# A change to a kernel

A Trainium2 kernel in Tile. Each change is traced through the code before it is run; then its result is given, and at the end why.

## The inputs

From the reference program:

~~~python
D_MODEL = 1024
BATCH = 1
SEQ = 1024
DEPTH = 1
N_META = 16
MLA_HEADS = 8
Q_LORA = 768
KV_LORA = 256
QK_NOPE = 128
QK_ROPE = 64
V_HEAD = 128
ROPE_THETA = 10000.0
Q_BLOCK = 128
NEG_INF = -1e30
SSD_INNER = 2 * D_MODEL
SSD_HEAD_DIM = 64
SSD_HEADS = SSD_INNER // SSD_HEAD_DIM
SSD_GROUPS = 4
SSD_HEADS_PER_GROUP = SSD_HEADS // SSD_GROUPS
SSD_STATE = 128
SSD_CONV = 4
SSD_CONV_DIM = SSD_INNER + 2 * SSD_GROUPS * SSD_STATE
CHUNK = 128
DT_MIN = 0.001
DT_MAX = 0.1
D_FF = 2816
FFN_CONV = 3
LN_EPS = 1e-5
RMS_EPS = 1e-6
DEEPNORM_ALPHA = (2 * DEPTH) ** 0.25
DEEPNORM_BETA = (8 * DEPTH) ** -0.25
IN_SIZES = (Q_LORA, KV_LORA, QK_ROPE, SSD_INNER, SSD_CONV_DIM, SSD_HEADS, D_MODEL, D_MODEL)
IN_COLS = sum(IN_SIZES)
kernel_name = "hybrid_mla_ssd_gated_deepnorm"
_first_inputs = setup_inputs
_narrow_inputs = setup_inputs
~~~

The reference program's inputs, by name, type and shape:

~~~text
x: float32 [1, 1024, 1024]
meta_tokens: float32 [16, 1024]
emb_ln_g: float32 [1024]
emb_ln_b: float32 [1024]
w_in: float32 [1, 1024, 8288]
q_norm_g: float32 [1, 768]
w_q_b: float32 [1, 768, 1536]
kv_norm_g: float32 [1, 256]
w_kv_b: float32 [1, 256, 2048]
w_o_attn: float32 [1, 1024, 1024]
ssd_conv_w: float32 [1, 4, 3072]
ssd_conv_b: float32 [1, 3072]
dt_bias: float32 [1, 32]
a_log: float32 [1, 32]
d_skip: float32 [1, 32]
ssd_norm_g: float32 [1, 2048]
w_o_ssd: float32 [1, 2048, 1024]
w_out: float32 [1, 1024, 1024]
ln1_g: float32 [1, 1024]
ln1_b: float32 [1, 1024]
w_up: float32 [1, 1024, 5632]
ffn_conv_w: float32 [1, 3, 5632]
ffn_conv_b: float32 [1, 5632]
w_down: float32 [1, 2816, 1024]
ln2_g: float32 [1, 1024]
ln2_b: float32 [1, 1024]
~~~

## The kernel

This version passes the check below. Parts that the changes do not touch are left out, as marked.

~~~python
from contextlib import ExitStack
import numpy as np
import concourse.bass as bass
import concourse.tile as tile
from concourse import mybir
from concourse._compat import with_exitstack
F32 = mybir.dt.float32
F32R = mybir.dt.float32r
I32 = mybir.dt.int32
AF = mybir.ActivationFunctionType
ALU = mybir.AluOpType
AX = mybir.AxisListType
P = 128
D = 1024
NMETA = 16
SEQ = 1024
T = NMETA + SEQ
KT = D // P
Q_LORA, KV_LORA, ROPE = 768, 256, 64
HEADS = 8
SSD_INNER, GROUPS, STATE, SHEADS = 2048, 4, 128, 32
DFF = 2816
NFF = DFF // P
LN_EPS, RMS_EPS = 1e-5, 1e-6
ALPHA = 2.0 ** 0.25
SCALE = (128 + 64) ** -0.5
NEG = -1e30
C0 = (0, 348, 696)
C1 = (348, 696, 1040)
E0 = (0, 344, 692)
NEED = 14
OUT0 = NMETA
S = 116
NSC = 9
QT = []
# ... lines 36 to 41 left out
O_Q, O_KV, O_PE = 0, 768, 1024
O_Z = 1088
O_X = O_Z + SSD_INNER
O_B = O_X + SSD_INNER
O_C = O_B + GROUPS * STATE
O_DT = O_C + GROUPS * STATE
O_GA = O_DT + SHEADS
O_GS = O_GA + D
B_Q, B_KV, B_DT = 0, 6, 8
B_B, B_C, B_X, B_Z, B_GA, B_GS = 9, 13, 17, 33, 49, 57
N_WIN = 65
_VC = {}
_n = 0
for _name, _w in (("emb_g", 8), ("emb_b", 8), ("q_g", 6), ("kv_g", 2), ("cw", 96), ("cb", 24),
                  ("sg", 16), ("dsk", 16), ("ln1_g", 8), ("ln1_b", 8), ("fw", 132), ("fb", 44),
                  ("dtb", 1), ("alog", 1)):
    _VC[_name] = _n
    _n += _w
NVC = _n
_CC = {}
_n = 0
for _name, _w in (("ident", 128), ("smask", 116), ("rot", 128), ("dup", 128), ("duprot", 128),
                  ("amask", 116)):
    _CC[_name] = _n
    _n += _w
NCC = _n
NCC1 = _CC["rot"]
FF_PARTS = ((0, 4), (4, 8), (8, 12), (12, 16), (16, 20), (20, 22))
G_ATT = 3
G_C = 4
G_D = 3
WPRIO = (35, 400)
FHEAD = 1
XPRIO = None
LATB = 7
EVD = 4
GSI = ((1,),(1,),(1,),(1,))
DCUT = ((0, 256), (256, 512), (512, 768), (768, 1024))
MAGIC = float(0x5F3759DF)
LOG1P = [1.0 / (2 * k + 1) for k in range(9)]
@with_exitstack
def tile_hybrid(ctx: ExitStack, tc: tile.TileContext, x, vecs, consts, cos, sin, win, wqb, wk, wv,
                woa, wos, wout, wup, wdn, wdl, ln2, out, dbg=None, stop=None):
    nc = tc.nc
    PS = bass.MemoryType.PSUM
    cp = ctx.enter_context(tc.tile_pool(name="const", bufs=1))
    wp = ctx.enter_context(tc.tile_pool(name="w", bufs=2))
    psum = {}
    def cut_psum(g):
        if psum:
            psum["s"].close()
        psum["s"] = ctx.enter_context(ExitStack())
        for k, b in (("g", g), ("c", 8 - g)):
            psum[k] = psum["s"].enter_context(tc.tile_pool(name=f"ps{k}", bufs=b, space=PS, reuse_waits="tile"))
    wprio = [WPRIO[0]]
    cut_psum(3)
    sm = ctx.enter_context(tc.tile_pool(name="sm", bufs=3))
    dr = ctx.enter_context(tc.tile_pool(name="dr", bufs=1, space=bass.MemoryType.DRAM))
    def dump(name, ap):
        if dbg is not None and name in dbg:
            nc.sync.dma_start(dbg[name], ap)
    V = cp.tile([P, NVC], F32, name="V")
    K = cp.tile([P, NCC1], F32, name="K")
    nc.scalar.dma_start(K, consts[:, :NCC1])
    nc.scalar.dma_start(V, vecs)
    ident = K[:, _CC["ident"]:_CC["ident"] + P]
    smask = K[:S, _CC["smask"]:_CC["smask"] + S]
    def vec(name, i=0, rows=P):
        return V[:rows, _VC[name] + i:_VC[name] + i + 1]
    ones = cp.tile([P, P], F32, name="ones")
    nc.vector.memset(ones, 1.0)
    hv = {}
    for nm in ("dsk", "sg"):
        hv[nm] = cp.tile([P, 16], F32, name=f"half_{nm}")
        nc.vector.tensor_scalar(hv[nm], V[:, _VC[nm]:_VC[nm] + 16], 0.5, None, ALU.mult)
    def f32(ap):
        return ap.bitcast(F32)
    def load_w(src, kt, ncol=P, wq=wp):
        with tc.high_priority(wprio[0]):
            raw = wp.tile([P, KT * P], F32, name="wraw", tag="wraw", bufs=2)
            nc.sync.dma_start(raw[:, :kt * ncol], src)
            per = 512 // ncol
            parts = -(-kt // per)
            per = -(-kt // parts)
            res = []
            for k0 in range(0, kt, per):
                n = min(per, kt - k0)
                h = wq.tile([P, 512], F32R, name="wh", tag="wh", bufs=4)
                l = wq.tile([P, 512], F32R, name="wl", tag="wl", bufs=4)
                r = raw[:, k0 * ncol:(k0 + n) * ncol]
                nc.scalar.copy(h[:, :n * ncol], r)
                nc.vector.tensor_sub(l[:, :n * ncol], r, f32(h[:, :n * ncol]))
                for j in range(n):
                    res.append((h[:, j * ncol:(j + 1) * ncol], l[:, j * ncol:(j + 1) * ncol]))
        return res
    def mm3(ps, lhs, rhs):
        n = len(lhs)
        for k in range(n):
            (ah, al), (bh, bl) = lhs[k], rhs[k]
            nc.tensor.matmul(ps, ah, bh, start=(k == 0), stop=False)
            nc.tensor.matmul(ps, al, bh, start=False, stop=False)
            nc.tensor.matmul(ps, ah, bl, start=False, stop=(k == n - 1))
    def gtile():
        return psum["g"].tile([P, 512], F32, name="g", tag="g")
    def ctile():
        return psum["c"].tile([P, 512], F32, name="c", tag="c")
    def split(H, L, src):
        nc.scalar.copy(H, src)
        nc.vector.tensor_sub(L, src, f32(H))
    def inv_root(ss, n, scale, eps):
# ... lines 152 to 156 left out
        v, r, t = (sm.tile([P, 4], F32, name=nm, tag=nm) for nm in ("iv", "ir", "it"))
# ... lines 158 to 161 left out
        for _ in range(3):
# ... lines 163 to 173 left out
    def rsqrt(r, v, t):
        nc.scalar.activation(r, v, AF.Ln)
        nc.scalar.activation(r, r, AF.Exp, scale=-0.5)
        nc.vector.tensor_mul(t, r, r)
        nc.vector.tensor_mul(t, t, v)
        nc.vector.tensor_scalar(t, t, -0.5, 1.5, ALU.mult, ALU.add)
        nc.vector.tensor_mul(r, r, t)
    def rsqrt_col(r, var, eps, v, t, w):
        nc.vector.tensor_scalar(v[:w], var, eps, None, ALU.add)
        nc.vector.tensor_scalar(r[:w].bitcast(I32), v[:w].bitcast(I32), -0.5, MAGIC, ALU.mult, ALU.add)
        nc.vector.tensor_scalar(v[:w], v[:w], -0.5, None, ALU.mult)
        for _ in range(3):
            nc.vector.scalar_tensor_tensor(t[:w], r[:w], r[:w], v[:w], ALU.mult, ALU.mult)
            nc.vector.scalar_tensor_tensor(r[:w], t[:w], 1.5, r[:w], ALU.add, ALU.mult)
    def pool(name, bufs, side=None):
        return tc.tile_pool(name=name, bufs=bufs, side=side, reuse_waits="tile")
    def dtile(name, shape):
        return dr.tile(shape, F32, name=name)
    h_d = [[dtile(f"h_d{k}_{c}", [P, 352]) for c in range(3)] for k in range(KT)]
    o_d = [dtile(f"o_d{k}", [P, T]) for k in range(HEADS - 2)]
# ... lines 194 to 197 left out
    kr_d = dtile("kr_d", [64, T])
    dt_d = dtile("dt_d", [64, T])
    cs_d = dtile("cs_d", [64, 3 * 348])
    sp = ctx.enter_context(tc.tile_pool(name="ssdc", bufs=1))
    tok = sp.tile([S, NSC, 64], F32, name="tok")
    def lo(c):
        return max(C0[c], NEED)
    h = [[None] * 3 for _ in range(KT)]
    def hs(c, t0, t1):
        return [tuple(a[:, t0 - E0[c]:t1 - E0[c]] for a in h[k][c]) for k in range(KT)]
# ... lines 208 to 215 left out
    for c in range(3):
# ... lines 217 to 219 left out
        for t0 in starts:
            xt = pa.tile([P, D], F32, name="xt", tag="xt", bufs=9)
            with tc.high_priority(XPRIO if c == 0 else None):
                nc.sync.dma_start(xt, x[t0:t0 + P])
            st = pa.tile([P, 2, 6], F32, name="st", tag="st")
            mv = pa.tile([P, 2], F32, name="mv", tag="mv", bufs=4)
            rs, ve, nw = (pa.tile([P, 1], F32, name=nm, tag=nm, bufs=4) for nm in ("rs", "ve", "nw"))
# ... lines 227 to 233 left out
        for f in range(KT):
# ... lines 235 to 237 left out
            H = py1.tile([P, 352], F32R, name="h", tag="h")
            L = py1.tile([P, 352], F32R, name="h", tag="h")
            t = p1.tile([P, 352], F32, name="ht", tag="lat", bufs=LATB)
# ... lines 241 to 249 left out
    def xtile(dt=F32R):
        return px.tile([P, 352], dt, name="a", tag="a")
# ... lines 252 to 255 left out
    def square_sum(ss, c, src, n):
        if ss[c] is None:
            ss[c] = p1.tile([P, 348], F32, name="lss", tag="lss", bufs=6)
            nc.scalar.activation(ss[c][:, :n], src, AF.Square)
        else:
            sq = p1.tile([P, 348], F32, name="lsq", tag="lsq", bufs=2)
            nc.scalar.activation(sq[:, :n], src, AF.Square)
            nc.vector.tensor_add(ss[c][:, :n], ss[c][:, :n], sq[:, :n])
    def rms_factor(r, ss, n, width):
        ps = ctile()
        nc.tensor.matmul(ps[:, :n], ones, ss[:, :n], start=True, stop=True)
        v = p1.tile([P, 348], F32, name="lv", tag="lv", bufs=1)
        nc.vector.tensor_scalar(v[:, :n], ps[:, :n], 1.0 / width, RMS_EPS, ALU.mult, ALU.add)
        rsqrt(r, v[:, :n], ss[:, :n])
    kvlat = [[None] * 3 for _ in range(2)]
    qlat = [[None] * 3 for _ in range(6)]
    kss, qss = [None] * 3, [None] * 3
    raw = {}
    def kv_latent(m, c, W):
        n = C1[c] - C0[c]
        ps = gtile()
        mm3(ps[:, :n], W, hs(c, C0[c], C1[c]))
        q = p1.tile([P, 352], F32, name="lat", tag="lat", bufs=LATB)
        nc.scalar.copy(q[:, :n], ps[:, :n])
        square_sum(kss, c, q[:, :n], n)
        raw[m, c] = q
    def kv_norm(c):
        n = C1[c] - C0[c]
        r = inv_root(kss[c], n, 1.0 / KV_LORA, RMS_EPS)
        for m in range(2):
            q = raw[m, c]
            nc.vector.scalar_tensor_tensor(q[:, :n], q[:, :n], vec("kv_g", m), r, ALU.mult, ALU.mult)
            H, L = xtile(), xtile()
            split(H[:, :n], L[:, :n], q[:, :n])
            kvlat[m][c] = (H, L)
    def dt_keys(c, W):
        n = C1[c] - C0[c]
        ps = gtile()
        mm3(ps[:, :n], W, hs(c, C0[c], C1[c]))
        k = p1.tile([P, 348], F32, name="kr", tag="kr", bufs=1)
        nc.scalar.copy(k[64:, :n], ps[64:, :n])
        nc.scalar.activation(k[:64, :n], ps[:64, :n], AF.Identity, bias=vec("dtb", 0, 64))
        nc.sync.dma_start(kr_d[:, C0[c]:C1[c]], k[64:, :n])
        nc.sync.dma_start(dt_d[:, C0[c]:C1[c]], k[:64, :n])
    def q_latent(m, c, W):
        n = C1[c] - lo(c)
        ps = gtile()
        mm3(ps[:, :n], W, hs(c, lo(c), C1[c]))
        H, L = xtile(), xtile()
        nc.scalar.activation(H[:, :n], ps[:, :n], AF.Copy, scale=vec("q_g", m))
        nc.vector.scalar_tensor_tensor(L[:, :n], ps[:, :n], vec("q_g", m), f32(H[:, :n]), ALU.mult, ALU.subtract)
        square_sum(qss, c, ps[:, :n], n)
        qlat[m][c] = (H, L)
    W = [load_w(win[b], KT, wq=q) for b, q in ((B_KV, wp), (B_KV + 1, wp), (B_DT, pw), (B_Q, pw))]
# ... lines 310 to 315 left out
    for m in range(1, 6):
        W = load_w(win[B_Q + m], KT, wq=pw if m % 2 else wp)
        for c in range(3):
            q_latent(m, c, W)
    qn_r = pq.tile([P, T], F32, name="qn_r")
# ... lines 321 to 327 left out
    p2 = eB.enter_context(pool("B2", 1))
    p2r = eB.enter_context(pool("rope", 1))
    K1 = p2r.tile([P, NCC - NCC1], F32, name="K1")
    nc.sync.dma_start(K1, consts[:, NCC1:])
    rotm, dupm, duprot, amask = (K1[a:b, _CC[nm] - NCC1:_CC[nm] - NCC1 + w] for nm, a, b, w in
                                 (("rot", 0, P, P), ("dup", 0, 64, P), ("duprot", 0, 64, P), ("amask", 0, S, S)))
    cost = p2r.tile([P, T], F32, name="cost")
    sint = p2r.tile([P, T], F32, name="sint")
    nc.sync.dma_start(cost, cos)
    nc.sync.dma_start(sint, sin)
    oh = [[None] * 3 for _ in range(HEADS)]
    ot6 = []
    def projected(name, W, lat, kt, lo_, bufs, factor=None):
        res = []
        for c in range(3):
            n = C1[c] - lo_(c)
            ps = gtile()
            mm3(ps[:, :n], W, [tuple(a[:, :n] for a in lat[k][c]) for k in range(kt)])
            H = p2.tile([P, 348], F32R, name=name, tag=name, bufs=bufs)
            L = p2.tile([P, 348], F32R, name=name, tag=name, bufs=bufs)
            src = ps[:, :n]
            if factor is not None:
                t = p2.tile([P, 348], F32, name="rt", tag="rt", bufs=2)
                nc.vector.tensor_mul(t[:, :n], src, factor[:, lo_(c):C1[c]])
                src = t[:, :n]
            split(H[:, :n], L[:, :n], src)
            res.append((H, L))
        return res
    for pr in range(HEADS // 2):
        W = load_w(wqb[HEADS + pr], 6)
        qst = [[], []]
        for c in range(3):
# ... lines 360 to 363 left out
            qr = p2.tile([P, 348], F32, name="qr", tag="qr", bufs=2)
            nc.vector.tensor_mul(qr[:, :n], ps[:, :n], qn_r[:, sl])
            rp = ctile()
            nc.tensor.matmul(rp[:, :n], rotm, qr[:, :n], start=True, stop=True)
            t = p2.tile([P, 348], F32, name="rt", tag="rt", bufs=2)
            nc.vector.tensor_mul(qr[:, :n], qr[:, :n], cost[:, sl])
            nc.vector.tensor_mul(t[:, :n], rp[:, :n], sint[:, sl])
            nc.vector.tensor_add(qr[:, :n], qr[:, :n], t[:, :n])
            for hh in range(2):
                st = p2.tile([P, 348], F32R, name="qst", tag="qst", bufs=8)
# ... lines 374 to 377 left out
        if pr == 0:
            kph = p2.tile([P, T], F32R, name="kph")
            kpl = p2.tile([P, T], F32R, name="kpl")
            for c in range(3):
                n = C1[c] - C0[c]
                sl = slice(C0[c], C1[c])
                k = p2.tile([64, 348], F32, name="krl", tag="qr", bufs=2)
                nc.sync.dma_start(k[:, :n], kr_d[:, sl])
                k1, k2 = ctile(), ctile()
                nc.tensor.matmul(k1[:, :n], dupm, k[:, :n], start=True, stop=True)
                nc.tensor.matmul(k2[:, :n], duprot, k[:, :n], start=True, stop=True)
                t = p2.tile([P, 348], F32, name="rt", tag="rt", bufs=2)
                t2 = p2.tile([P, 348], F32, name="rt", tag="rt", bufs=2)
                nc.vector.tensor_mul(t[:, :n], k1[:, :n], cost[:, sl])
                nc.vector.tensor_mul(t2[:, :n], k2[:, :n], sint[:, sl])
                nc.vector.tensor_add(t[:, :n], t[:, :n], t2[:, :n])
                split(kph[:, sl], kpl[:, sl], t[:, :n])
        W = load_w(wv[pr], 2, 256)
        vt = []
        for j in range(NSC):
# ... lines 398 to 401 left out
            v = p2.tile([S, 256], F32, name="v", tag="v", bufs=15)
            nc.scalar.copy(v[:w], ps[:w, :256])
            vt.append(v)
        for hh in range(2):
            hd = 2 * pr + hh
            kn = projected("kn", load_w(wk[hd], 2), kvlat, 2, lambda c: C0[c], 8)
            qn = projected("qn", load_w(wqb[hd], 6), qlat, 6, lo, 10, qn_r)
            if hd == HEADS - 1:
                for k in [HEADS - 2, *range(HEADS - 2)]:
                    for c in range(3):
                        n = C1[c] - lo(c)
                        if k == HEADS - 2:
                            of = ot6[c]
                        else:
                            of = p2.tile([P, 348], F32, name="of", tag="of", bufs=6)
                            nc.sync.dma_start(of[:, :n], o_d[k][:, lo(c):C1[c]])
                        H, L = xtile(), xtile()
                        split(H[:, :n], L[:, :n], of[:, :n])
                        oh[k][c] = (H[:, :n], L[:, :n])
            for c in range(3):
                a0 = lo(c)
                n = C1[c] - a0
                Pt = []
                for _, q0, m in [t for t in QT if t[0] == c]:
                    nk = q0 + m
                    o = q0 - a0
                    mx, nm, rs, al, ri = (p2.tile([P, 4], F32, name=t_, tag=t_, bufs=4) for t_ in
                                          ("mx", "nm", "rs", "al", "ri"))
                    pts, kcs = [], []
                    for z in range(c + 1):
                        kc = min(nk, C1[z]) - C0[z]
                        kx = min(max(kc + kc % 2, 256), C1[z] - C0[z])
                        s = ctile()
                        st, (qh, ql), (kh, kl) = qst[hh][c], qn[c], kn[z]
                        so = s[:m, :kx]
                        sl = slice(C0[z], C0[z] + kx)
                        a = slice(64 * hh, 64 * hh + 64)
                        nc.tensor.matmul(so, qh[:, o:o + m], kh[:, :kx], start=True, stop=False)
                        nc.tensor.matmul(so, qh[:, o:o + m], kl[:, :kx], start=False, stop=False)
                        nc.tensor.matmul(so, ql[:, o:o + m], kh[:, :kx], start=False, stop=False)
                        nc.tensor.matmul(so, st[:, o:o + m], kph[:, sl], start=False, stop=False)
                        nc.tensor.matmul(so, st[a, o:o + m], kpl[a, sl], start=False, stop=True)
                        if z == c:
                            nc.vector.tensor_add(s[:m, kc - m:kc], s[:m, kc - m:kc], amask[:m, :m])
                        nc.vector.reduce_max(mx[:m, z:z + 1], s[:m, :kc], axis=AX.X)
                        nc.vector.tensor_scalar(nm[:m, z:z + 1], mx[:m, z:z + 1], -SCALE, None, ALU.mult)
                        pt = p2.tile([P, 348], F32, name="p", tag="p", bufs=12)
                        nc.scalar.activation(pt[:m, :kc], s[:m, :kc], AF.Exp, bias=nm[:m, z:z + 1], scale=SCALE,
                                             accum_out=rs[:m, z:z + 1])
                        pts.append(pt)
                        kcs.append(kc)
                    if c:
                        nc.vector.tensor_reduce(nm[:m, 3:4], nm[:m, :c + 1], AX.X, ALU.min)
                        nc.scalar.activation(al[:m, :c + 1], mx[:m, :c + 1], AF.Exp, bias=nm[:m, 3:4], scale=SCALE)
                        nc.vector.tensor_mul(rs[:m, :c + 1], rs[:m, :c + 1], al[:m, :c + 1])
                        nc.vector.reduce_sum(ri[:m, 3:4], rs[:m, :c + 1], axis=AX.X)
                        nc.vector.reciprocal(ri[:m, 3:4], ri[:m, 3:4])
                        nc.vector.tensor_scalar(ri[:m, :c + 1], al[:m, :c + 1], ri[:m, 3:4], None, ALU.mult)
                    else:
                        nc.vector.reciprocal(ri[:m, 0:1], rs[:m, 0:1])
                    for z, kc in enumerate(kcs):
                        nc.vector.tensor_scalar(pts[z][:m, :kc], pts[z][:m, :kc], ri[:m, z:z + 1], None, ALU.mult)
                    nb = -(-nk // S)
                    full = min(nb * S, T) - C0[c]
                    if full > kc:
                        nc.gpsimd.memset(pts[c][:m, kc:full], 0.0)
                    Pt.append((pts, o, m, nb))
                ops = ctile()
                nbmax = max(t[3] for t in Pt)
                for j in range(nbmax):
                    w = min(S, T - j * S)
                    k0 = (j % 3) * S
                    vis = [t for t in Pt if t[3] > j]
                    o0 = vis[0][1]
                    tp = ctile()
                    for pts, o, m, nb in vis:
                        nc.tensor.transpose(tp[:w, o:o + m], pts[j // 3][:m, k0:k0 + w], ident[:m, :m])
                    ptt = p2.tile([S, 348], F32, name="ptt", tag="ptt", bufs=3)
                    if j % 2:
                        nc.vector.tensor_copy(ptt[:w, o0:n], tp[:w, o0:n])
                    else:
                        nc.scalar.copy(ptt[:w, o0:n], tp[:w, o0:n])
                    nc.tensor.matmul(ops[:, o0:n], vt[j][:w, hh * P:(hh + 1) * P], ptt[:w, o0:n],
                                     start=(j == 0), stop=(j == nbmax - 1))
                if hd < HEADS - 1:
                    ot = p2.tile([P, 348], F32, name="ot", tag="of", bufs=6)
                    nc.scalar.copy(ot[:, :n], ops[:, :n])
                    if hd < HEADS - 2:
                        nc.sync.dma_start(o_d[hd][:, a0:C1[c]], ot[:, :n])
                    else:
                        ot6.append(ot)
                else:
                    H, L = xtile(), xtile()
                    split(H[:, :n], L[:, :n], ops[:, :n])
                    oh[hd][c] = (H[:, :n], L[:, :n])
# ... lines 497 to 502 left out
    def ytile():
        return pyy.tile([P, 352], F32R, name="h", tag="h")
    with pool("B3", 1) as p3:
        yat = {}
        def o_proj(m):
            W = load_w(woa[m], KT)
            for c in range(3):
                n = C1[c] - lo(c)
                ps = gtile()
                mm3(ps[:, :n], W, [oh[k][c] for k in range(KT)])
                t = p3.tile([P, 348], F32, name="ya", tag="ya", bufs=12)
                nc.scalar.copy(t[:, :n], ps[:, :n])
                yat[m, c] = t
        def gate(blk, m, dst, use):
            W = load_w(win[blk + m], KT)
            for c in range(3):
                n = C1[c] - lo(c)
                ps = gtile()
                mm3(ps[:, :n], W, hs(c, lo(c), C1[c]))
                t = p3.tile([P, 348], F32, name="ga", tag="ga", bufs=4)
                nc.scalar.activation(t[:, :n], ps[:, :n], AF.Tanh, scale=0.5)
                if use is not None:
                    nc.vector.scalar_tensor_tensor(t[:, :n], t[:, :n], 1.0, use[m, c][:, :n], ALU.add, ALU.mult)
                nc.sync.dma_start(dst[m][:, lo(c):C1[c]], t[:, :n])
        def dt_chain():
            na = p3.tile([64, 1], F32, name="na")
            nc.scalar.activation(na, vec("alog", 0, 64), AF.Exp)
            nc.vector.tensor_scalar(na, na, -1.0, None, ALU.mult)
            N = 348
            for c in range(3):
                n = C1[c] - C0[c]
                xx, dt, u, w, q = (p3.tile([64, N], F32, name=nm, tag=nm) for nm in ("xx", "dt", "u", "w", "q"))
# ... lines 535 to 560 left out
        for k in range(KT):
            for c in range(3):
                n = C1[c] - E0[c]
                of = p3.tile([P, 352], F32, name="hf", tag="hf", bufs=6)
                nc.sync.dma_start(of[:, :n], h_d[k][c][:, :n])
                H, L = ytile(), ytile()
# ... lines 567 to 582 left out
    NB = 348
    cut_psum(G_C)
    with pool("G", 3, "right") as pgs, pool("C", 1) as p:
        def conv(blk, ct, tag, bufs):
            W = load_w(win[blk], KT)
            res = []
            for c in range(3):
                n = C1[c] - C0[c]
                hal = C0[c] - E0[c]
                ps = gtile()
                mm3(ps[:, :n + hal], W, hs(c, E0[c], C1[c]))
                t = p.tile([P, NB], F32, name=tag, tag=tag, bufs=bufs)
                nc.scalar.activation(t[:, :n], ps[:, hal:hal + n], AF.Identity, bias=vec("cb", ct),
                                     scale=vec("cw", 3 * 24 + ct))
                for s in (1, 2, 3):
                    l = 0 if hal else s
                    nc.vector.scalar_tensor_tensor(t[:, l:n], ps[:, hal + l - s:hal + n - s],
                                                   vec("cw", (3 - s) * 24 + ct), t[:, l:n], ALU.mult, ALU.add)
                th = p.tile([P, NB], F32, name="th", tag="th", bufs=4)
                nc.scalar.activation(th[:, :n], t[:, :n], AF.Tanh, scale=0.5)
                nc.vector.scalar_tensor_tensor(t[:, :n], th[:, :n], 1.0, t[:, :n], ALU.add, ALU.mult)
                if n < NB:
                    nc.gpsimd.memset(t[:, n:], 0.0)
                res.append(t)
            return res
        def gs_gate(m):
            W = load_w(win[B_GS + m], KT)
            for c in range(3):
                n = C1[c] - lo(c)
                ps = gtile()
                mm3(ps[:, :n], W, hs(c, lo(c), C1[c]))
                t = pgs.tile([P, 348], F32, name="ga", tag="ga")
                nc.scalar.activation(t[:, :n], ps[:, :n], AF.Tanh, scale=0.5)
                nc.sync.dma_start(ts_d[m][:, lo(c):C1[c]], t[:, :n])
        def norm_factors(g, ssq):
            for b in range(3):
                n = C1[b] - C0[b]
                off = lo(b) - C0[b]
                r = ssq[b]
                nc.scalar.copy(r[:, off:n], inv_root(r[:, off:n], n - off, 0.25 / 512, RMS_EPS))
                nc.sync.dma_start(rr_d[g][:, lo(b):C1[b]], r[:, off:n])
        ngs = 0
        late = None
        for g in range(GROUPS):
# ... lines 627 to 629 left out
            for b in range(3):
# ... lines 631 to 633 left out
                bk = p.tile([S, 3 * P], F32, name="btok", tag="btok", bufs=6)
# ... lines 635 to 640 left out
                ck = p.tile([S, NB], F32, name="cbt", tag="cbt", bufs=6)
# ... lines 642 to 646 left out
            for i in range(4):
# ... lines 648 to 650 left out
                ac = p.tile([P, 2, 3 * NB], F32, name="ac", tag="ac", bufs=2)
                nc.sync.dma_start(ac, cs_d[2 * ti:2 * ti + 2].rearrange("(o h) t -> o h t", o=1)
                                  .broadcast_to([P, 2, 3 * NB]))
                cd = p.tile([P, 2, NSC], F32, name="cd", tag="cd", bufs=2)
# ... lines 655 to 657 left out
                for b in range(3):
# ... lines 659 to 663 left out
                    xd = p.tile([S, 3, 2, 64], F32, name="xd", tag="xd", bufs=2)
# ... lines 665 to 667 left out
                    xe = p.tile([S, 3, 2, 64], F32, name="xe", tag="xe", bufs=2)
                    nst = 3 if b < 2 else 2
                    G = []
                    for hh in range(2):
                        hd = 2 * ti + hh
                        G_ = p.tile([S, NB], F32, name="G", tag="G", bufs=4)
# ... lines 674 to 691 left out
                    for k in range(nst):
                        starts.append(prev)
                        nx = p.tile([P, P], F32, name="pv", tag="pv", bufs=6)
# ... lines 695 to 710 left out
                    y = p.tile([P, NB], F32, name="y", tag="y", bufs=4)
# ... lines 712 to 723 left out
                    tz = p.tile([P, NB], F32, name="tz", tag="th", bufs=4)
# ... lines 725 to 728 left out
                    if i == 0:
                        ssq[b] = p.tile([P, NB], F32, name="ssq", tag="ssq", bufs=6)
# ... lines 731 to 746 left out
    cut_psum(G_D)
    h1 = [[None] * 3 for _ in range(KT)]
    pt = ctx.enter_context(pool("T", 16))
    def ttile(name):
        return pt.tile([P, 352], F32, name=name, tag="t")
    with pool("Dd", 1) as p:
        def ext(c):
            a0 = max(E0[c], NEED)
            return a0, C1[c] - a0, a0 - E0[c]
        yh = {}
        def load_y(c):
            a0, n, _ = ext(c)
            for g in range(GROUPS):
                rt = p.tile([P, 352], F32, name="rr", tag="rr", bufs=2)
                nc.sync.dma_start(rt[:, :n], rr_d[g][:, a0:C1[c]])
                for ti in range(4 * g, 4 * g + 4):
                    yt = p.tile([P, 352], F32, name="yl", tag="yl", bufs=3)
# ... lines 764 to 766 left out
                    H = p.tile([P, 352], F32R, name="yh", tag="yh", bufs=34)
                    L = p.tile([P, 352], F32R, name="yh", tag="yh", bufs=34)
# ... lines 769 to 785 left out
        for c in range(3):
# ... lines 787 to 789 left out
            for m in range(KT):
                W = load_w(wos[m, :, :KT * P], KT) + load_w(wos[m, :, KT * P:], KT)
                ps = gtile()
                mm3(ps[:, :n], W, [yh[k] for k in range(16)])
                t = p.tile([P, 352], F32, name="ts", tag="yl", bufs=3)
                ml = p.tile([P, 352], F32, name="ml", tag="ml", bufs=2)
# ... lines 796 to 799 left out
                H = p.tile([P, 352], F32R, name="mx", tag="mx", bufs=17)
                L = p.tile([P, 352], F32R, name="mx", tag="mx", bufs=17)
# ... lines 802 to 806 left out
            for m in range(KT):
                W = load_w(wout[m], KT)
# ... lines 809 to 811 left out
                hr = p.tile([P, 352], F32, name="hr", tag="ml", bufs=2)
# ... lines 813 to 820 left out
            for m in range(KT):
                r = rs[m]
                nc.vector.scalar_tensor_tensor(r[:, :n], r[:, :n], vec("ln1_g", m), rd, ALU.mult, ALU.mult)
                H, L = ytile(), ytile()
# ... lines 825 to 834 left out
    with pool("px2", 50) as px2, pool("E", 2) as p:
        def xtile(dt=F32R):
            return px2.tile([P, 352], dt, name="a", tag="a")
        g2 = p.tile([P, D], F32, name="g2", bufs=1)
        b2 = p.tile([P, D], F32, name="b2", bufs=1)
# ... lines 840 to 842 left out
        NF = [C1[c] - F0[c] for c in range(3)]
# ... lines 844 to 858 left out
        def glu(c, a, b):
            n = NF[c]
            nc.vector.tensor_mul(a[:, :n], a[:, :n], b[:, :n])
            H, L = xtile(), xtile()
            split(H[:, :n], L[:, :n], a[:, :n])
            return H, L
        for pi, (f0, f1) in enumerate(FF_PARTS[:-1]):
# ... lines 866 to 868 left out
            for fs, cs in ((range(f0, f0 + head), (0, 1)), (range(f0, f0 + head), (2,)), (range(f0 + head, f1), (0, 1, 2))):
                for f in fs:
                    uv = []
                    for ti in (f, f + NFF):
                        W = load_w(wup[ti], KT)
# ... lines 874 to 879 left out
            for m in range(KT):
                W = load_w(wdn[m, :, f0 * P:f1 * P], kt)
                for c in range(3):
# ... lines 883 to 885 left out
                    A = acc[m][c]
                    if pi == 0:
                        H, L = h1[m][c]
# ... lines 889 to 895 left out
        def last_down(c, dh):
            if not wd:
                for k in range(f1 - f0):
                    raw = p.tile([P, D], F32, name="wdr", tag="yt", bufs=1)
                    nc.sync.dma_start(raw, wdl[k])
                    row = []
                    for q0, q1 in DCUT:
                        H, L = ytile(), ytile()
# ... lines 904 to 907 left out
            for o, w in [(0, n % P)] + [(n % P + P * j, P) for j in range(n // P)]:
# ... lines 909 to 921 left out
                st = p.tile([P, 2, 6], F32, name="st", tag="st")
                for q in range(2):
                    nc.vector.bn_stats(st[:w, q], pss[q][:w])
                mv = p.tile([P, 4], F32, name="mv", tag="mv")
                nc.vector.bn_aggr(mv[:w, :2], st[:w].rearrange("p a b -> p (a b)"))
                rs, ve, nw = (p.tile([P, 1], F32, name=nm, tag=nm) for nm in ("rs", "ve", "nw"))
                rsqrt_col(rs, mv[:w, 1:2], LN_EPS, ve, nw, w)
                nc.vector.scalar_tensor_tensor(nw[:w], mv[:w, 0:1], -1.0, rs[:w], ALU.mult, ALU.mult)
                if c < 2:
                    yt = p.tile([P, D], F32, name="yt", tag="yt", bufs=1)
                else:
                    yt = wp.tile([P, D], F32, name="wraw", tag="wraw", bufs=2)
# ... lines 934 to 947 left out
def _blocks(w, cols, kt, ncol=P):
    b = w[:, cols].reshape(kt, P, len(cols))
    return np.ascontiguousarray(b.transpose(1, 0, 2).reshape(P, kt * len(cols)))
def _prepare(inp):
# ... lines 952 to 964 left out
    wqb = np.stack([_blocks(wq, c, 6) for c in cols])
    wkv = inp["w_kv_b"][0]
    wk = np.stack([_blocks(wkv, r(h * 256, h * 256 + 128), 2) for h in range(HEADS)])
# ... lines 968 to 970 left out
    def full(w, n, kt):
        return np.stack([_blocks(w, r(i * P, (i + 1) * P), kt) for i in range(n)])
# ... lines 973 to 979 left out
    def put(name, v):
        v = v.reshape(-1, P).T
        vecs[:, _VC[name]:_VC[name] + v.shape[1]] = v
# ... lines 983 to 994 left out
    for k, nm in (("dtb", "dt_bias"), ("alog", "a_log")):
        vecs[:64, _VC[k]] = np.concatenate([inp[nm][0], inp[nm][0]])
    ln2 = np.stack([inp["ln2_g"][0], inp["ln2_b"][0]])
    consts = np.zeros((P, NCC), np.float32)
    def cput(name, rows, v):
        consts[rows, _CC[name]:_CC[name] + v.shape[1]] = v
    eye = np.eye(P, dtype=np.float32)
    rot = np.zeros((64, 64), np.float32)
    for m in range(32):
        rot[m + 32, m] = -1.0
        rot[m, m + 32] = 1.0
    z = np.zeros((64, 64), np.float32)
    cput("ident", slice(0, P), eye)
    cput("rot", slice(0, P), np.block([[rot, z], [z, rot]]))
    cput("dup", slice(0, 64), np.concatenate([eye[:64, :64]] * 2, 1))
    cput("duprot", slice(0, 64), np.concatenate([rot, rot], 1))
# ... lines 1011 to 1014 left out
    ang = np.arange(T, dtype=np.float32)[:, None] * inv[None, :]
    ang = np.concatenate([ang] * 4, -1).T
    cos = np.ascontiguousarray(np.cos(ang).astype(np.float32))
    sin = np.ascontiguousarray(np.sin(ang).astype(np.float32))
    return {"x": np.concatenate([inp["meta_tokens"], inp["x"].reshape(SEQ, D)], 0), "vecs": vecs, "consts": consts, "cos": cos, "sin": sin, "win": win, "wqb": wqb, "wk": wk, "wv": wv,
            "woa": woa, "wos": wos, "wout": wout, "wup": wup, "wdn": wdn, "wdl": wdl, "ln2": ln2}
def kernel(**inputs):
    import concourse.bacc as _bacc
    import concourse.tile as _tile
    from concourse.bass_utils import run_bass_kernel_spmd as _run
    arrays = _prepare(inputs)
    nc = _bacc.Bacc("TRN2", target_bir_lowering=False, num_devices=1)
    aps = {k: nc.dram_tensor(k, a.shape, mybir.dt.from_np(a.dtype), kind="ExternalInput").ap() for k, a in arrays.items()}
    o = nc.dram_tensor("out", (SEQ, D), F32, kind="ExternalOutput").ap()
    with _tile.TileContext(nc) as tc:
        tile_hybrid(tc, *[aps[k] for k in arrays], o)
    r = _run(nc, [arrays], core_ids=[0])
    return r.results[0]["out"].reshape(1, SEQ, D)
~~~

## The check

Each version is built for the chip and then run in the instruction-level simulator with its race detector on. The run must end, and the outputs must be finite and agree with the reference within bounds. A version can fail by a data race, a semaphore race, a deadlock, NaN or inf, wrong values, a read of memory that it has not written, or a refusal by the build. The simulator fills memory that was never written with NaN and refuses most reads of bytes that still belong to an earlier tile. Tile gives a tile its slot at its first write; tiles of one tag take their slots in the order in which the code first writes them, while other ready work may be reordered; a deadlock over slots is found when the kernel is built.

## Change 1, to the kernel above

~~~diff
--- before.py
+++ after.py
@@ -60,16 +60,15 @@
 NVC = _n
 _CC = {}
 _n = 0
-for _name, _w in (("ident", 128), ("smask", 116), ("rot", 128), ("dup", 128), ("duprot", 128),
+for _name, _w in (("ident", 128), ("smask", 116),
                   ("amask", 116)):
     _CC[_name] = _n
     _n += _w
 NCC = _n
-NCC1 = _CC["rot"]
+NCC1 = _CC["amask"]
 FF_PARTS = ((0, 4), (4, 8), (8, 12), (12, 16), (16, 20), (20, 22))
 G_ATT = 3
-G_C = 4
-G_D = 3
+RTB = 2
 WPRIO = (35, 400)
 FHEAD = 1
 XPRIO = None
@@ -329,8 +328,7 @@
     p2r = eB.enter_context(pool("rope", 1))
     K1 = p2r.tile([P, NCC - NCC1], F32, name="K1")
     nc.sync.dma_start(K1, consts[:, NCC1:])
-    rotm, dupm, duprot, amask = (K1[a:b, _CC[nm] - NCC1:_CC[nm] - NCC1 + w] for nm, a, b, w in
-                                 (("rot", 0, P, P), ("dup", 0, 64, P), ("duprot", 0, 64, P), ("amask", 0, S, S)))
+    amask = K1[:S]
     cost = p2r.tile([P, T], F32, name="cost")
     sint = p2r.tile([P, T], F32, name="sint")
     nc.sync.dma_start(cost, cos)
@@ -347,13 +345,15 @@
             L = p2.tile([P, 348], F32R, name=name, tag=name, bufs=bufs)
             src = ps[:, :n]
             if factor is not None:
-                t = p2.tile([P, 348], F32, name="rt", tag="rt", bufs=2)
+                t = p2.tile([P, 348], F32, name="rt", tag="rt", bufs=RTB)
                 nc.vector.tensor_mul(t[:, :n], src, factor[:, lo_(c):C1[c]])
                 src = t[:, :n]
             split(H[:, :n], L[:, :n], src)
             res.append((H, L))
         return res
-    for pr in range(HEADS // 2):
+    kph = p2.tile([P, T], F32R, name="kph")
+    kpl = p2.tile([P, T], F32R, name="kpl")
+    def pair(pr):
         W = load_w(wqb[HEADS + pr], 6)
         qst = [[], []]
         for c in range(3):
@@ -363,33 +363,31 @@
             mm3(ps[:, :n], W, [tuple(a[:, :n] for a in qlat[k][c]) for k in range(6)])
             qr = p2.tile([P, 348], F32, name="qr", tag="qr", bufs=2)
             nc.vector.tensor_mul(qr[:, :n], ps[:, :n], qn_r[:, sl])
-            rp = ctile()
-            nc.tensor.matmul(rp[:, :n], rotm, qr[:, :n], start=True, stop=True)
-            t = p2.tile([P, 348], F32, name="rt", tag="rt", bufs=2)
+            t = p2.tile([P, 348], F32, name="rt", tag="rt", bufs=RTB)
+            for a in range(0, P, 32):
+                nc.sync.dma_start(t[a:a + 32, :n], qr[a ^ 32:(a ^ 32) + 32, :n])
             nc.vector.tensor_mul(qr[:, :n], qr[:, :n], cost[:, sl])
-            nc.vector.tensor_mul(t[:, :n], rp[:, :n], sint[:, sl])
+            nc.vector.tensor_mul(t[:, :n], t[:, :n], sint[:, sl])
             nc.vector.tensor_add(qr[:, :n], qr[:, :n], t[:, :n])
             for hh in range(2):
-                st = p2.tile([P, 348], F32R, name="qst", tag="qst", bufs=8)
+                st = p2.tile([P, 348], F32R, name="qst", tag="qst", bufs=7)
                 a, b = slice(64 * hh, 64 * hh + 64), slice(64 - 64 * hh, 128 - 64 * hh)
                 nc.scalar.copy(st[a, :n], qr[a, :n])
                 nc.vector.tensor_sub(st[b, :n], qr[a, :n], f32(st[a, :n]))
                 qst[hh].append(st)
         if pr == 0:
-            kph = p2.tile([P, T], F32R, name="kph")
-            kpl = p2.tile([P, T], F32R, name="kpl")
             for c in range(3):
                 n = C1[c] - C0[c]
                 sl = slice(C0[c], C1[c])
-                k = p2.tile([64, 348], F32, name="krl", tag="qr", bufs=2)
-                nc.sync.dma_start(k[:, :n], kr_d[:, sl])
-                k1, k2 = ctile(), ctile()
-                nc.tensor.matmul(k1[:, :n], dupm, k[:, :n], start=True, stop=True)
-                nc.tensor.matmul(k2[:, :n], duprot, k[:, :n], start=True, stop=True)
-                t = p2.tile([P, 348], F32, name="rt", tag="rt", bufs=2)
-                t2 = p2.tile([P, 348], F32, name="rt", tag="rt", bufs=2)
-                nc.vector.tensor_mul(t[:, :n], k1[:, :n], cost[:, sl])
-                nc.vector.tensor_mul(t2[:, :n], k2[:, :n], sint[:, sl])
+                t = p2.tile([P, 348], F32, name="krl", tag="qr", bufs=2)
+                t2 = p2.tile([P, 348], F32, name="krr", tag="rt", bufs=RTB)
+                for a in (0, 64):
+                    nc.sync.dma_start(t[a:a + 64, :n], kr_d[:, sl])
+                for a in range(0, P, 32):
+                    b = (a ^ 32) % 64
+                    nc.sync.dma_start(t2[a:a + 32, :n], kr_d[b:b + 32, sl])
+                nc.vector.tensor_mul(t[:, :n], t[:, :n], cost[:, sl])
+                nc.vector.tensor_mul(t2[:, :n], t2[:, :n], sint[:, sl])
                 nc.vector.tensor_add(t[:, :n], t[:, :n], t2[:, :n])
                 split(kph[:, sl], kpl[:, sl], t[:, :n])
         W = load_w(wv[pr], 2, 256)
@@ -402,98 +400,115 @@
             v = p2.tile([S, 256], F32, name="v", tag="v", bufs=15)
             nc.scalar.copy(v[:w], ps[:w, :256])
             vt.append(v)
-        for hh in range(2):
-            hd = 2 * pr + hh
-            kn = projected("kn", load_w(wk[hd], 2), kvlat, 2, lambda c: C0[c], 8)
-            qn = projected("qn", load_w(wqb[hd], 6), qlat, 6, lo, 10, qn_r)
-            if hd == HEADS - 1:
-                for k in [HEADS - 2, *range(HEADS - 2)]:
-                    for c in range(3):
-                        n = C1[c] - lo(c)
-                        if k == HEADS - 2:
-                            of = ot6[c]
-                        else:
-                            of = p2.tile([P, 348], F32, name="of", tag="of", bufs=6)
-                            nc.sync.dma_start(of[:, :n], o_d[k][:, lo(c):C1[c]])
-                        H, L = xtile(), xtile()
-                        split(H[:, :n], L[:, :n], of[:, :n])
-                        oh[k][c] = (H[:, :n], L[:, :n])
+        return qst, vt
+    def scores(hd, c, qst, kn, qn):
+        hh = hd % 2
+        a0 = lo(c)
+        n = C1[c] - a0
+        Pt = []
+        for _, q0, m in [t for t in QT if t[0] == c]:
+            nk = q0 + m
+            o = q0 - a0
+            mx, nm, rs, al, ri = (p2.tile([P, 4], F32, name=t_, tag=t_, bufs=4) for t_ in
+                                  ("mx", "nm", "rs", "al", "ri"))
+            pts, kcs = [], []
+            for z in range(c + 1):
+                kc = min(nk, C1[z]) - C0[z]
+                kx = min(max(kc + kc % 2, 256), C1[z] - C0[z])
+                s = ctile()
+                st, (qh, ql), (kh, kl) = qst[hh][c], qn[c], kn[z]
+                so = s[:m, :kx]
+                sl = slice(C0[z], C0[z] + kx)
+                a = slice(64 * hh, 64 * hh + 64)
+                nc.tensor.matmul(so, qh[:, o:o + m], kh[:, :kx], start=True, stop=False)
+                nc.tensor.matmul(so, qh[:, o:o + m], kl[:, :kx], start=False, stop=False)
+                nc.tensor.matmul(so, ql[:, o:o + m], kh[:, :kx], start=False, stop=False)
+                nc.tensor.matmul(so, st[:, o:o + m], kph[:, sl], start=False, stop=False)
+                nc.tensor.matmul(so, st[a, o:o + m], kpl[a, sl], start=False, stop=True)
+                if z == c:
+                    nc.vector.tensor_add(s[:m, kc - m:kc], s[:m, kc - m:kc], amask[:m, :m])
+                nc.vector.reduce_max(mx[:m, z:z + 1], s[:m, :kc], axis=AX.X)
+                nc.vector.tensor_scalar(nm[:m, z:z + 1], mx[:m, z:z + 1], -SCALE, None, ALU.mult)
+                pt = p2.tile([P, 348], F32, name="p", tag="p", bufs=15)
+                nc.scalar.activation(pt[:m, :kc], s[:m, :kc], AF.Exp, bias=nm[:m, z:z + 1], scale=SCALE,
+                                     accum_out=rs[:m, z:z + 1])
+                pts.append(pt)
+                kcs.append(kc)
+            if c:
+                nc.vector.tensor_reduce(nm[:m, 3:4], nm[:m, :c + 1], AX.X, ALU.min)
+                nc.scalar.activation(al[:m, :c + 1], mx[:m, :c + 1], AF.Exp, bias=nm[:m, 3:4], scale=SCALE)
+                nc.vector.tensor_mul(rs[:m, :c + 1], rs[:m, :c + 1], al[:m, :c + 1])
+                nc.vector.reduce_sum(ri[:m, 3:4], rs[:m, :c + 1], axis=AX.X)
+                nc.vector.reciprocal(ri[:m, 3:4], ri[:m, 3:4])
+                nc.vector.tensor_scalar(ri[:m, :c + 1], al[:m, :c + 1], ri[:m, 3:4], None, ALU.mult)
+            else:
+                nc.vector.reciprocal(ri[:m, 0:1], rs[:m, 0:1])
+            for z, kc in enumerate(kcs):
+                nc.vector.tensor_scalar(pts[z][:m, :kc], pts[z][:m, :kc], ri[:m, z:z + 1], None, ALU.mult)
+            nb = -(-nk // S)
+            full = min(nb * S, T) - C0[c]
+            if full > kc:
+                nc.gpsimd.memset(pts[c][:m, kc:full], 0.0)
+            Pt.append((pts, o, m, nb))
+        return Pt
+    def weighted(hd, c, Pt, vt):
+        hh = hd % 2
+        a0 = lo(c)
+        n = C1[c] - a0
+        ops = ctile()
+        nbmax = max(t[3] for t in Pt)
+        for j in range(nbmax):
+            w = min(S, T - j * S)
+            k0 = (j % 3) * S
+            vis = [t for t in Pt if t[3] > j]
+            o0 = vis[0][1]
+            tp = ctile()
+            for pts, o, m, nb in vis:
+                nc.tensor.transpose(tp[:w, o:o + m], pts[j // 3][:m, k0:k0 + w], ident[:m, :m])
+            ptt = p2.tile([S, 348], F32, name="ptt", tag="ptt", bufs=3)
+            if j % 2:
+                nc.vector.tensor_copy(ptt[:w, o0:n], tp[:w, o0:n])
+            else:
+                nc.scalar.copy(ptt[:w, o0:n], tp[:w, o0:n])
+            nc.tensor.matmul(ops[:, o0:n], vt[j][:w, hh * P:(hh + 1) * P], ptt[:w, o0:n],
+                             start=(j == 0), stop=(j == nbmax - 1))
+        if hd < HEADS - 1:
+            ot = p2.tile([P, 348], F32, name="ot", tag="of", bufs=4)
+            nc.scalar.copy(ot[:, :n], ops[:, :n])
+            if hd < HEADS - 2:
+                nc.sync.dma_start(o_d[hd][:, a0:C1[c]], ot[:, :n])
+            else:
+                ot6.append(ot)
+        else:
+            H, L = xtile(), xtile()
+            split(H[:, :n], L[:, :n], ops[:, :n])
+            oh[hd][c] = (H[:, :n], L[:, :n])
+    def others():
+        for k in [HEADS - 2, *range(HEADS - 2)]:
             for c in range(3):
-                a0 = lo(c)
-                n = C1[c] - a0
-                Pt = []
-                for _, q0, m in [t for t in QT if t[0] == c]:
-                    nk = q0 + m
-                    o = q0 - a0
-                    mx, nm, rs, al, ri = (p2.tile([P, 4], F32, name=t_, tag=t_, bufs=4) for t_ in
-                                          ("mx", "nm", "rs", "al", "ri"))
-                    pts, kcs = [], []
-                    for z in range(c + 1):
-                        kc = min(nk, C1[z]) - C0[z]
-                        kx = min(max(kc + kc % 2, 256), C1[z] - C0[z])
-                        s = ctile()
-                        st, (qh, ql), (kh, kl) = qst[hh][c], qn[c], kn[z]
-                        so = s[:m, :kx]
-                        sl = slice(C0[z], C0[z] + kx)
-                        a = slice(64 * hh, 64 * hh + 64)
-                        nc.tensor.matmul(so, qh[:, o:o + m], kh[:, :kx], start=True, stop=False)
-                        nc.tensor.matmul(so, qh[:, o:o + m], kl[:, :kx], start=False, stop=False)
-                        nc.tensor.matmul(so, ql[:, o:o + m], kh[:, :kx], start=False, stop=False)
-                        nc.tensor.matmul(so, st[:, o:o + m], kph[:, sl], start=False, stop=False)
-                        nc.tensor.matmul(so, st[a, o:o + m], kpl[a, sl], start=False, stop=True)
-                        if z == c:
-                            nc.vector.tensor_add(s[:m, kc - m:kc], s[:m, kc - m:kc], amask[:m, :m])
-                        nc.vector.reduce_max(mx[:m, z:z + 1], s[:m, :kc], axis=AX.X)
-                        nc.vector.tensor_scalar(nm[:m, z:z + 1], mx[:m, z:z + 1], -SCALE, None, ALU.mult)
-                        pt = p2.tile([P, 348], F32, name="p", tag="p", bufs=12)
-                        nc.scalar.activation(pt[:m, :kc], s[:m, :kc], AF.Exp, bias=nm[:m, z:z + 1], scale=SCALE,
-                                             accum_out=rs[:m, z:z + 1])
-                        pts.append(pt)
-                        kcs.append(kc)
-                    if c:
-                        nc.vector.tensor_reduce(nm[:m, 3:4], nm[:m, :c + 1], AX.X, ALU.min)
-                        nc.scalar.activation(al[:m, :c + 1], mx[:m, :c + 1], AF.Exp, bias=nm[:m, 3:4], scale=SCALE)
-                        nc.vector.tensor_mul(rs[:m, :c + 1], rs[:m, :c + 1], al[:m, :c + 1])
-                        nc.vector.reduce_sum(ri[:m, 3:4], rs[:m, :c + 1], axis=AX.X)
-                        nc.vector.reciprocal(ri[:m, 3:4], ri[:m, 3:4])
-                        nc.vector.tensor_scalar(ri[:m, :c + 1], al[:m, :c + 1], ri[:m, 3:4], None, ALU.mult)
-                    else:
-                        nc.vector.reciprocal(ri[:m, 0:1], rs[:m, 0:1])
-                    for z, kc in enumerate(kcs):
-                        nc.vector.tensor_scalar(pts[z][:m, :kc], pts[z][:m, :kc], ri[:m, z:z + 1], None, ALU.mult)
-                    nb = -(-nk // S)
-                    full = min(nb * S, T) - C0[c]
-                    if full > kc:
-                        nc.gpsimd.memset(pts[c][:m, kc:full], 0.0)
-                    Pt.append((pts, o, m, nb))
-                ops = ctile()
-                nbmax = max(t[3] for t in Pt)
-                for j in range(nbmax):
-                    w = min(S, T - j * S)
-                    k0 = (j % 3) * S
-                    vis = [t for t in Pt if t[3] > j]
-                    o0 = vis[0][1]
-                    tp = ctile()
-                    for pts, o, m, nb in vis:
-                        nc.tensor.transpose(tp[:w, o:o + m], pts[j // 3][:m, k0:k0 + w], ident[:m, :m])
-                    ptt = p2.tile([S, 348], F32, name="ptt", tag="ptt", bufs=3)
-                    if j % 2:
-                        nc.vector.tensor_copy(ptt[:w, o0:n], tp[:w, o0:n])
-                    else:
-                        nc.scalar.copy(ptt[:w, o0:n], tp[:w, o0:n])
-                    nc.tensor.matmul(ops[:, o0:n], vt[j][:w, hh * P:(hh + 1) * P], ptt[:w, o0:n],
-                                     start=(j == 0), stop=(j == nbmax - 1))
-                if hd < HEADS - 1:
-                    ot = p2.tile([P, 348], F32, name="ot", tag="of", bufs=6)
-                    nc.scalar.copy(ot[:, :n], ops[:, :n])
-                    if hd < HEADS - 2:
-                        nc.sync.dma_start(o_d[hd][:, a0:C1[c]], ot[:, :n])
-                    else:
-                        ot6.append(ot)
+                n = C1[c] - lo(c)
+                if k == HEADS - 2:
+                    of = ot6[c]
                 else:
-                    H, L = xtile(), xtile()
-                    split(H[:, :n], L[:, :n], ops[:, :n])
-                    oh[hd][c] = (H[:, :n], L[:, :n])
+                    of = p2.tile([P, 348], F32, name="of", tag="of", bufs=4)
+                    nc.sync.dma_start(of[:, :n], o_d[k][:, lo(c):C1[c]])
+                H, L = xtile(), xtile()
+                split(H[:, :n], L[:, :n], of[:, :n])
+                oh[k][c] = (H[:, :n], L[:, :n])
+    last = None
+    for hd in range(HEADS):
+        if hd % 2 == 0:
+            qst, vt = pair(hd // 2)
+        kn = projected("kn", load_w(wk[hd], 2), kvlat, 2, lambda c: C0[c], 8)
+        qn = projected("qn", load_w(wqb[hd], 6), qlat, 6, lo, 10, qn_r)
+        for c in range(3):
+            Pt = scores(hd, c, qst, kn, qn)
+            if last:
+                weighted(*last)
+                if last[:2] == (HEADS - 2, 2):
+                    others()
+            last = (hd, c, Pt, vt)
+    weighted(*last)
     eB.close()
     wprio[0] = WPRIO[1]
     if stop == "B":
@@ -581,7 +596,6 @@
     if stop == "B3":
         return
     NB = 348
-    cut_psum(G_C)
     with pool("G", 3, "right") as pgs, pool("C", 1) as p:
         def conv(blk, ct, tag, bufs):
             W = load_w(win[blk], KT)
@@ -744,7 +758,6 @@
             ngs += 1
     if stop == "C":
         return
-    cut_psum(G_D)
     h1 = [[None] * 3 for _ in range(KT)]
     pt = ctx.enter_context(pool("T", 16))
     def ttile(name):
@@ -999,15 +1012,7 @@
     def cput(name, rows, v):
         consts[rows, _CC[name]:_CC[name] + v.shape[1]] = v
     eye = np.eye(P, dtype=np.float32)
-    rot = np.zeros((64, 64), np.float32)
-    for m in range(32):
-        rot[m + 32, m] = -1.0
-        rot[m, m + 32] = 1.0
-    z = np.zeros((64, 64), np.float32)
     cput("ident", slice(0, P), eye)
-    cput("rot", slice(0, P), np.block([[rot, z], [z, rot]]))
-    cput("dup", slice(0, 64), np.concatenate([eye[:64, :64]] * 2, 1))
-    cput("duprot", slice(0, 64), np.concatenate([rot, rot], 1))
     i = np.arange(S)
     cput("amask", slice(0, S), np.where(i[None, :] > i[:, None], NEG, 0.0).astype(np.float32))
     cput("smask", slice(0, S), np.where(i[:, None] > i[None, :], 0.0, 0.25).astype(np.float32))
@@ -1015,7 +1020,8 @@
     ang = np.arange(T, dtype=np.float32)[:, None] * inv[None, :]
     ang = np.concatenate([ang] * 4, -1).T
     cos = np.ascontiguousarray(np.cos(ang).astype(np.float32))
-    sin = np.ascontiguousarray(np.sin(ang).astype(np.float32))
+    sgn = np.where(np.arange(P) % ROPE < ROPE // 2, -1.0, 1.0).astype(np.float32)[:, None]
+    sin = np.ascontiguousarray(np.sin(ang).astype(np.float32) * sgn)
     return {"x": np.concatenate([inp["meta_tokens"], inp["x"].reshape(SEQ, D)], 0), "vecs": vecs, "consts": consts, "cos": cos, "sin": sin, "win": win, "wqb": wqb, "wk": wk, "wv": wv,
             "woa": woa, "wos": wos, "wout": wout, "wup": wup, "wdn": wdn, "wdl": wdl, "ln2": ln2}
 def kernel(**inputs):
~~~

### Trace

1. The diff in order.
- Constants: `rot`, `dup` and `duprot` leave `_CC`; `NCC1 = _CC["amask"]`; `G_C` and `G_D` go, `RTB = 2` comes.
- `amask = K1[:S]`; the rope matrices are gone.
- `projected` takes `bufs=RTB`; `kph`/`kpl` are named before the loop; the pair body becomes `pair(pr)`.
- Query rope: `rotm` matmul replaced by four DMAs `qr` to `t`; tag `qst` 8 to 7.
- Key rope: two matmuls replaced by six DMAs from `kr_d` into tags `qr` and `rt`.
- Attention is cut into `scores` and `weighted`, with `weighted` one step late; `p` 12 to 15, `of` 6 to 4; `others()` moves.
- `cut_psum(G_C)` and `cut_psum(G_D)` go. Host: matrices removed, `sin` signed.

2. Constant columns. ident 0..127, smask 128..243, amask 244..359, so NCC = 360 and NCC1 = 244. `K` holds ident and smask. `K1` is [128, 116], and `K1[:S]` is [116, 116]. `cput("amask", slice(0, S), ...)` writes that block and the K1 DMA carries it. `amask[:m, :m]` stays inside. Closed.

3. Does the rotation keep its sign? Before, `rot[m+32, m] = -1` gave out[m] = -q[m+32], and `rot[m, m+32] = 1` gave out[m+32] = q[m]. Now a=0 reads 32..63, a=32 reads 0..31, a=64 reads 96..127 and a=96 reads 64..95. `sgn` is -1 where p % 64 < 32 and +1 elsewhere, the same products. All of `t[:, :n]` is written by the four DMAs before `tensor_mul(t, t, sint)`. The in-place `qr` multiply must follow the DMA reads, and Tile orders that write after read with semaphores. Both sides are fp32 SBUF, so there is no cast on the sync queue.

4. Keys. `t[0:64]` and `t[64:128]` both take `kr_d[:, sl]`. For `t2`, b = 32, 0, 32, 0 at a = 0, 32, 64, 96, equal to `duprot` apart from the sign that `sint` carries. `kr_d` is written by `dt_keys` over C0..C1 of every c. Each trip uses one `qr` and one `rt` slot, and two of each exist. Closed.

5. Space in B2, per partition. `p` adds 3 x 1408 = 4224; `of` gives back 2816 and `qst` 1408; K1 gives back 384 x 4 = 1536. The sum is 1536 bytes less. Closed.

6. PSUM. Phase C keeps the 3 + 5 split instead of 4 + 4, with the same total of eight banks. `conv` and `gs_gate` hold one g tile at a time. Phase D asked for 3 already. Nothing printed uses the removed names. The omitted parts of C cannot be counted, but they gain a c bank.

7. Tag `p`. The QT builder is omitted; with S = 116 and widths 334, 348 and 344 there are three query tiles per c, so Pt holds 3, 6 and 9. At `scores(hd, 2)` the held tiles are 6 + 9 = 15, exactly the slots. At `scores(hd+1, 0)` they are 9 + 3 = 12. At c=1 they are 3 + 6 = 9. Closed at equality.

8. Tags `qst`, `kn`, `qn`. `scores(odd, 2)` is written before the next `pair`, so every reader of the old `qst` precedes the new writes; 6 of 7 fit. Each head's kn and qn readers also all lie in `scores`, before the next projection. Closed.

9. Tag `of` and the x tiles. For hd=6, `ot6` holds three tiles. The third comes from `weighted(6, 2)`, and `others()` follows at once and consumes them first, leaving one more slot free of four. `others()` comes after `projected("qn", ...)` of head 7, so the latents' last readers are already written. Closed.

10. Tag `v`, 15 slots, nine per pair. Is the old set free when `pair(1)` writes the new one? At hd=2, `last` is `(1, 2, Pt, vt)`. The call sequence is `pair(1)`, kn, qn, `scores(2, 0)`, then `weighted(1, 2)`. That last call reads `vt[j]` for j = 0..8, since nbmax is 9. So nine old v are live throughout `pair(1)`. The new v0..v5 take the six spare slots; v6, v7 and v8 need old slots, which only `weighted(1, 2)` frees.

11. Can `weighted(1, 2)` overtake? Its `ops` and `tp` are c tiles. Tag `c` is first written in code order, so the score tiles `s` of `scores(2, 0)` must come first. Those need `qn[0]` and `kn[0]`, which `projected` makes through `gtile()`.

12. Are g slots available? The printed part of the v loop is `nc.scalar.copy(v[:w], ps[:w, :256])`; the allocation of `ps` is in the omitted 398-401. Every printed `mm3` destination with its allocation shown (kv_latent, dt_keys, q_latent, projected, o_proj, gate, conv, gs_gate and the `wos` product of phase D) is a `gtile()`. On that pattern, v6, v7 and v8 fill all three g banks (`G_ATT = 3`), each waiting for its copy into a v slot. The kn projection then finds no g bank. The cycle is: v6 copy needs an old v slot; that needs `weighted(1, 2)`; that needs the s tiles of `scores(2, 0)`; those need kn; kn needs the g bank held by v6.

13. The other case: if `ps` there is a c tile, three of five c banks are held and g stays free. kn and qn proceed, `s` runs through the two remaining banks, and then `ops` plus `tp` fit in exactly two. `weighted(1, 2)` then frees the v slots and no cycle exists. The finding therefore rests on one allocation, and the naming pattern points to g.

14. Did the old order have this? There the `ops` matmuls of head 1, c=2 were written before the next pair's v, so the old slots freed without help from later tiles. The exposure is new.

15. Weighing. Rope signs, key copies, constants, space, `p`, `of` and PSUM counts all close. The remaining danger is the 15 v slots against 9 live plus 9 new, with the release delayed behind work that needs g banks. If the v projection uses g tiles, this is certain on every schedule and would be found at build. Forecast: a slot deadlock, with a pass as the alternative should those products sit in c tiles.

Verdict before the run: it deadlocks (chance of passing: 36 in 100).

### Result

The version deadlocked.

~~~text
DeadlockException: Deadlock detected!
Tile v_3213 (needed by I-3214, InstTensorCopy from kernel.py::401) is waiting for a slot of tag 'v' (without tag= or offset=, a tile's tag is its name) of pool 'B2' (bufs=15); all of that tag's slots are held by v_1921, v_1930, v_1939, v_1948, v_1957, v_1966, v_1975, v_1984, v_1993, v_3159, v_3168, v_3177, v_3186, v_3195, v_3204.
Tile g_3239 (needed by I-3240, InstMatmult from kernel.py::140) is waiting for a slot of tag 'g' (without tag= or offset=, a tile's tag is its name) of pool 'psg' (bufs=3); all of that tag's slots are held by g_3206, g_3215, g_3224.
Tile wh_3824 (needed by I-3826, InstTensorCopy from kernel.py::131) is waiting for a slot of tag 'wh' (without tag= or offset=, a tile's tag is its name) of pool 'w' (bufs=4); all of that tag's slots are held by wh_3235, wh_3274, wh_3278, wh_3785.
Tile wraw_4448 (needed by I-4449, InstDMACopy from kernel.py::121) is waiting for a slot of tag 'wraw' (without tag= or offset=, a tile's tag is its name) of pool 'w' (bufs=2); all of that tag's slots are held by wraw_3822, wraw_4333.
If the tiles on a line above must be live at the same time, raise bufs= for their tag or give some of them another tag.
  line 1035, in kernel: with _tile.TileContext(nc) as tc:
~~~

## Trying a fix

Steps 10 to 12 found it: v_3213 is the new v6, refused beside nine old tiles (v_1921 to v_1993) and six new ones; g_3206, g_3215 and g_3224 hold psg, and g_3239 waits. The value projection must follow `weighted(1, 2)`, its only source of freed slots.

~~~diff
--- before.py
+++ after.py
@@ -391,4 +391,6 @@
                 nc.vector.tensor_add(t[:, :n], t[:, :n], t2[:, :n])
                 split(kph[:, sl], kpl[:, sl], t[:, :n])
+        return qst
+    def values(pr):
         W = load_w(wv[pr], 2, 256)
         vt = []
@@ -401,5 +403,5 @@
             nc.scalar.copy(v[:w], ps[:w, :256])
             vt.append(v)
-        return qst, vt
+        return vt
     def scores(hd, c, qst, kn, qn):
         hh = hd % 2
@@ -499,5 +501,5 @@
     for hd in range(HEADS):
         if hd % 2 == 0:
-            qst, vt = pair(hd // 2)
+            qst = pair(hd // 2)
         kn = projected("kn", load_w(wk[hd], 2), kvlat, 2, lambda c: C0[c], 8)
         qn = projected("qn", load_w(wqb[hd], 6), qlat, 6, lo, 10, qn_r)
@@ -508,4 +510,6 @@
                 if last[:2] == (HEADS - 2, 2):
                     others()
+            if c == 0 and hd % 2 == 0:
+                vt = values(hd // 2)
             last = (hd, c, Pt, vt)
     weighted(*last)
~~~

The old nine v are last read before `values` is written, so fifteen slots suffice and no g bank waits on later work. Scores need no v, and `last` takes the new list first at c=0. No buffer grows, and `weighted` stays one step late. Remaining risks: a left-out line that needs a name from `pair`, tag `p` at exactly fifteen, and the unprinted g tiles of phase C, now on three banks. A pass looks likelier. Chance of passing: 76 in 100.

The patched version passed the check.

The run confirms that calling `values` after `weighted` removes the deadlock with 15 `v` slots; it was not run on a chip. The patch cures the fault. It gives up having a new pair's values written ahead of that head's projections and first scores. "must follow `weighted(1, 2)`" is too strong: three more `v` slots, if SBUF has room for them, would also break the cycle. The forecast's risks in left-out lines did not materialise.

## Why change 1 failed

The rule that decides the case is the one stated with the check: tiles of one tag are first written in code order, so the delayed call cannot take its `c` tiles ahead of the score tiles written before it. Before the change, the output matmuls of head 1 preceded the next pair's values in the code, so the old slots freed without help from later tiles.

On a chip. The build stops while the instructions are being ordered, so no program exists and nothing reaches a chip.

The trace in hindsight. The forecast of a slot deadlock was right. Steps 10 to 12 decided it and hold.

Step 12 inferred from the pattern of `gtile()` that the left-out value products use `g`; the message confirms it. Step 13's alternative with `c` tiles is thereby moot, and was not run. Step 5 is wrong about the pool: `K1` is in pool `rope`, so its 1536 bytes come back there, and the counted changes within B2 sum to zero; the total saved is as stated. Step 7 took three query tiles per c from a left-out builder. The patched version keeps 15 `p`, 7 `qst` and 4 `of` slots, the copied rotation and the signed `sin`, so its pass supports those closings in the simulator.

To carry over. When a software pipeline delays a consumer past the producer of the next set, count old plus new tiles of each tag, and check whether the delayed consumer must wait, through another tag's order and banks, for work queued behind that producer.
